# A change to a kernel

A Trainium2 kernel in Tile. Each change is traced through the code before it is run; then its result is given, and at the end why.

## The inputs

From the reference program:

~~~python
D_MODEL = 1024
BATCH = 1
SEQ = 512
DEPTH = 2
GRID_W = 64
HEAD_DIM = 64
N_HEADS_TOTAL = D_MODEL // HEAD_DIM
A_HEADS = N_HEADS_TOTAL // 4
B_Q_HEADS = N_HEADS_TOTAL // 2
B_KV_HEADS = B_Q_HEADS // 4
C_HEADS = N_HEADS_TOTAL // 4
A_WIDTH = A_HEADS * HEAD_DIM
B_Q_WIDTH = B_Q_HEADS * HEAD_DIM
B_KV_WIDTH = B_KV_HEADS * HEAD_DIM
C_WIDTH = C_HEADS * HEAD_DIM
N_BRANCH = 3
IN_SPLIT_SIZES = (A_WIDTH, A_WIDTH, A_WIDTH, B_Q_WIDTH, B_KV_WIDTH, B_KV_WIDTH,
                  C_WIDTH, C_WIDTH, C_WIDTH, N_BRANCH * D_MODEL)
IN_WIDTH = 3 * A_WIDTH + B_Q_WIDTH + 2 * B_KV_WIDTH + 3 * C_WIDTH + N_BRANCH * D_MODEL
A_PATTERNS = ((128, 1), (512, 4), (2048, 16))
C_WIN_ROWS = 8
C_WIN_COLS = 16
Q_BLOCK = 128
ROPE_THETA = 10000.0
D_FF = 3 * D_MODEL
CONV_WIDTH = 3
EPS = 1e-6
NEG_INF = -1e30
kernel_name = 'hybrid_gated_dilated_axial_neighborhood_encoder'
_drawn_inputs = setup_inputs
def setup_inputs(seed: int = 0) -> dict:
    key = jax.random.key(seed)
    ks = jax.random.split(key, 16)
    f32 = jnp.float32
    def nrm(k, shape, scale):
        return jax.random.normal(k, shape, f32) * scale
    kb = jax.random.split(ks[5], 3)
    w_branch = jnp.concatenate([
        nrm(kb[0], (DEPTH, A_WIDTH, D_MODEL), A_WIDTH ** -0.5),
        nrm(kb[1], (DEPTH, B_Q_WIDTH, D_MODEL), B_Q_WIDTH ** -0.5),
        nrm(kb[2], (DEPTH, C_WIDTH, D_MODEL), C_WIDTH ** -0.5)], axis=1)
    return {
        'x': nrm(ks[0], (BATCH, SEQ, D_MODEL), 1.0),
        'w_in': nrm(ks[1], (DEPTH, D_MODEL, IN_WIDTH), D_MODEL ** -0.5),
        'b_gate': nrm(ks[2], (DEPTH, N_BRANCH * D_MODEL), 0.1),
        'qk_gain': 1.0 + nrm(ks[3], (DEPTH, N_BRANCH, 2, HEAD_DIM), 0.05),
        'rel_pos_bias': nrm(ks[4], (DEPTH, C_HEADS, 2 * C_WIN_ROWS - 1, 2 * C_WIN_COLS - 1), 0.5),
        'w_branch': w_branch,
        'w_out': nrm(ks[6], (DEPTH, D_MODEL, D_MODEL), D_MODEL ** -0.5),
        'norm_mix': 1.0 + nrm(ks[7], (DEPTH, D_MODEL), 0.05),
        'norm_ffn': 1.0 + nrm(ks[8], (DEPTH, D_MODEL), 0.05),
        'w_up': nrm(ks[9], (DEPTH, D_MODEL, 2 * D_FF), D_MODEL ** -0.5),
        'conv_w': nrm(ks[10], (DEPTH, CONV_WIDTH, 2 * D_FF), CONV_WIDTH ** -0.5),
        'conv_b': nrm(ks[11], (DEPTH, 2 * D_FF), 0.02),
        'w_down': nrm(ks[12], (DEPTH, D_FF, D_MODEL), D_FF ** -0.5),
    }
def setup_inputs(seed=0):
    import zlib
    import numpy as np
    out = dict(_drawn_inputs(seed))
    spreads = {}
    factors = {'b_gate': 7.395, 'qk_gain': 4.835, 'norm_mix': 3.452}
    for name, (base, spread) in spreads.items():
        noise = np.random.default_rng([zlib.crc32(name.encode()), seed]).standard_normal(out[name].shape)
        drawn = base * np.exp(spread * noise) if base else spread * noise
        out[name] = __import__('jax').numpy.asarray(drawn.astype(out[name].dtype))
    for name, factor in factors.items():
        out[name] = (out[name] * factor).astype(out[name].dtype)
    return out
~~~

## The kernel

This version passes the check below.

~~~python
from contextlib import ExitStack
import numpy as np
import concourse.bacc as bacc
import concourse.bass as bass
import concourse.tile as tile
from concourse import mybir
from concourse.bass_utils import run_bass_kernel_spmd
from concourse._compat import with_exitstack
F32 = mybir.dt.float32
F32R = mybir.dt.float32r
I32 = mybir.dt.int32
AF = mybir.ActivationFunctionType
ALU = mybir.AluOpType
AX = mybir.AxisListType
PSUM = bass.MemoryType.PSUM
SEQ, D, DFF, DEPTH = 512, 1024, 3072, 2
KD = D // 128
KF = DFF // 128
EPS = 1e-6
BIG = 1e30
NSMALL = 3 * 48 + 48 + 24 + 8 + 8
GRID = np.arange(SEQ).reshape(8, 4, 16).transpose(1, 0, 2).reshape(SEQ)
QA, KA, VA = 0, 256, 512
QB, KB, VB = 768, 1280, 1408
QC, KC, VC = 1536, 1792, 2048
GATE = 2304
@with_exitstack
def encoder(
    ctx: ExitStack,
    tc: tile.TileContext,
    xT: bass.AP,
    w: bass.AP,
    small: bass.AP,
    gains: bass.AP,
    rpb: bass.AP,
    bias_a: bass.AP,
    mask_c: bass.AP,
    rope: bass.AP,
    ident_d: bass.AP,
    out: bass.AP,
):
    nc = tc.nc
    pool = lambda name, **kw: ctx.enter_context(tc.tile_pool(name=name, bufs=1, **kw))
    const = pool("const")
    wpool = pool("wpool")
    res = pool("res")
    ps_acc = pool("ps_acc", space=PSUM)
    ps_s = pool("ps_s", space=PSUM)
    uid = [0]
    def nm(s):
        uid[0] += 1
        return f"{s}_{uid[0]}"
    params = const.tile([128, DEPTH, NSMALL], F32, name="params")
    nc.gpsimd.dma_start(out=params, in_=small)
    ident = const.tile([128, 128], F32, name="ident")
    x_all = res.tile([128, KD, SEQ], F32, name="x_all")
    x = [x_all[:, j] for j in range(KD)]
    for a, b in ((0, 1), (1, 2), (2, 4), (4, 8)):
        nc.scalar.dma_start(out=x_all[:, a:b], in_=xT[:, a:b, :])
    nc.gpsimd.dma_start(out=ident, in_=ident_d)
    ones = const.tile([128, 1], F32, name="ones")
    nc.vector.memset(ones, 1.0)
    maskc = const.tile([128, 112], F32, name="maskc")
    nc.gpsimd.dma_start(out=maskc, in_=mask_c)
    granule = [0]
    def next_w():
        i = granule[0]
        granule[0] += 1
        with tc.high_priority(offset=4000):
            src = wpool.tile([128, 512], F32, tag="raw", bufs=4, name=nm("raw"))
            nc.sync.dma_start(out=src, in_=w[i // 2][:, i % 2, :])
            hi = wpool.tile([128, 512], F32R, tag="whi", bufs=3, name=nm("whi"))
            nc.scalar.copy(hi, src)
            lo = wpool.tile([128, 512], F32R, tag="wlo", bufs=3, name=nm("wlo"))
            nc.vector.tensor_tensor(out=lo, in0=src, in1=hi.bitcast(F32), op=ALU.subtract)
        return hi, lo
    def urgent():
        return tc.high_priority(offset=1000)
    def soon():
        return tc.high_priority(offset=1200)
    def mm3(ps, lh, ll, rh, rl, first, last):
        nc.tensor.matmul(ps, lhsT=lh, rhs=rh, start=first, stop=False)
        nc.tensor.matmul(ps, lhsT=lh, rhs=rl, start=False, stop=False)
        nc.tensor.matmul(ps, lhsT=ll, rhs=rh, start=False, stop=last)
    def feature_group(nk, rhs, evac):
        ps = []
        def step(k):
            if k == 0:
                ps.extend(ps_acc.tile([128, 512], F32, tag="acc", bufs=5, name=nm("acc")) for _ in range(4))
            wh, wl = next_w()
            rh, rl = rhs(k)
            for m in range(4):
                s = slice(m * 128, (m + 1) * 128)
                mm3(ps[m], wh[:, s], wl[:, s], rh, rl, k == 0, k == nk - 1)
                if k == nk - 1:
                    with urgent():
                        evac(m, ps[m])
        return [lambda k=k: step(k) for k in range(nk)]
    def token_group(lhs, width, evac):
        ps = []
        per = 512 // width
        def step(g):
            if g == 0:
                ps.extend(ps_acc.tile([128, 512], F32, tag="acc", bufs=5, name=nm("acc")) for _ in range(4))
            wh, wl = next_w()
            for b in range(4):
                t = slice(b * 128, (b + 1) * 128)
                o = ps[b][:, :width]
                for j in range(per):
                    k = g * per + j
                    c = slice(j * width, (j + 1) * width)
                    xh, xl = lhs(k)
                    nc.tensor.matmul(o, lhsT=xh[:, t], rhs=wh[:, c], start=k == 0, stop=False)
                    nc.tensor.matmul(o, lhsT=xh[:, t], rhs=wl[:, c], start=False, stop=False)
                    nc.tensor.matmul(o, lhsT=xl[:, t], rhs=wh[:, c], start=False, stop=k == KD - 1)
                if g == KD // per - 1:
                    with urgent():
                        evac(b, o)
        return [lambda g=g: step(g) for g in range(KD // per)]
    def run(steps):
        for f in steps:
            f()
    def weave(steps, fill, lead=0):
        run(fill[:lead])
        rest, done, n = fill[lead:], 0, len(steps)
        for i, f in enumerate(steps):
            f()
            upto = (i + 1) * len(rest) // n
            run(rest[done:upto])
            done = upto
    def normed(xs, g, tag, p):
        hs, ls = [], []
        for j in range(KD):
            h = p.tile([128, SEQ], F32R, tag=tag, bufs=2 * KD, name=nm("xh"))
            nc.scalar.activation(out=h, in_=xs[j], func=AF.Copy, scale=g[:, j : j + 1])
            l = p.tile([128, SEQ], F32R, tag=tag, bufs=2 * KD, name=nm("xl"))
            nc.vector.scalar_tensor_tensor(
                out=l, in0=xs[j], scalar=g[:, j : j + 1], in1=h.bitcast(F32), op0=ALU.mult, op1=ALU.subtract
            )
            hs.append(h)
            ls.append(l)
        return hs, ls
    def rsqrt_mean(out, ss, n, width, p):
        x = p.tile([128, 32], F32, tag="nx", bufs=2, name=nm("nx"))[:, :width]
        t = p.tile([128, 32], F32, tag="nt", bufs=2, name=nm("nt"))[:, :width]
        guess = out.bitcast(I32)
        nc.vector.tensor_scalar(out=x, in0=ss, scalar1=1.0 / n, scalar2=EPS, op0=ALU.mult, op1=ALU.add)
        nc.vector.tensor_scalar(
            out=guess, in0=x.bitcast(I32), scalar1=1, scalar2=None, op0=ALU.logical_shift_right
        )
        nc.vector.tensor_scalar(out=guess, in0=guess, scalar1=-1, scalar2=0x5F3759DF, op0=ALU.mult, op1=ALU.add)
        for _ in range(3):
            nc.vector.tensor_tensor(out=t, in0=out, in1=out, op=ALU.mult)
            nc.vector.scalar_tensor_tensor(out=t, in0=t, scalar=-0.5, in1=x, op0=ALU.mult, op1=ALU.mult)
            nc.vector.scalar_tensor_tensor(out=out, in0=t, scalar=1.5, in1=out, op0=ALU.add, op1=ALU.mult)
    def rms(xs, p, acc_tag, sq_tag):
        acc = p.tile([128, SEQ], F32, tag=acc_tag, bufs=1, name=nm("ssacc"))
        for j in range(KD):
            if j == 0:
                nc.scalar.activation(out=acc, in_=xs[0], func=AF.Square)
                continue
            sq = p.tile([128, SEQ], F32, tag=sq_tag, bufs=3, name=nm("sq"))
            nc.scalar.activation(out=sq, in_=xs[j], func=AF.Square)
            nc.vector.tensor_tensor(out=acc, in0=acc, in1=sq, op=ALU.add)
        col = const.tile([128, 8], F32, tag="rcol", bufs=2, name=nm("rcol"))
        rb = const.tile([128, SEQ], F32, tag="rb", bufs=1, name=nm("rb"))
        def columns():
            ps = ps_s.tile([128, 512], F32, tag="b", bufs=3, name=nm("ss"))
            for b in range(4):
                nc.tensor.matmul(
                    ps[:, b : b + 1], lhsT=acc[:, b * 128 : (b + 1) * 128], rhs=ones, start=True, stop=True
                )
            rsqrt_mean(col[:, 0:4], ps[:, 0:4], D, 4, const)
        def rows():
            pb = ps_s.tile([128, 512], F32, tag="b", bufs=3, name=nm("rbp"))
            for b in range(4):
                nc.tensor.transpose(pb[:, b * 128 : (b + 1) * 128], col[:, b : b + 1].to_broadcast([128, 128]), ident)
            nc.scalar.copy(rb, pb)
        return columns, rows, col, rb
    for l in range(DEPTH):
        sm = params[:, l]
        cw = sm[:, 0:144].rearrange("p (c t) -> p c t", c=3)
        cb = sm[:, 144:192]
        bg = sm[:, 192:216]
        g_mix = sm[:, 216:224]
        g_ffn = sm[:, 224:232]
        nc.vector.tensor_scalar(out=bg, in0=bg, scalar1=0.5, scalar2=None, op0=ALU.mult)
        with ExitStack() as actx:
            at = actx.enter_context(tc.tile_pool(name=f"att{l}", bufs=1, reuse_waits="tile"))
            xh, xl = normed(x, g_mix, "A", res)
            columns, rows, rcol, rb = rms(x, at, "o", "qT")
            gn = at.tile([128, 3, 2, 2, 64], F32, tag="gn", name=nm("gn"))
            nc.scalar.dma_start(
                out=gn.rearrange("p a b c d -> p (a b c d)"), in_=gains[l : l + 1, :].to_broadcast([128, 768])
            )
            for br, s in ((0, -0.125), (1, 0.125), (2, -0.125)):
                nc.vector.tensor_scalar(
                    out=gn[:, br, 0], in0=gn[:, br, 0], scalar1=s, scalar2=None, op0=ALU.mult
                )
            def rope_table(br):
                raw_t = at.tile([128, 2, 4, 64], F32, tag="tmp", bufs=2, name=nm("rope_raw"))
                nc.scalar.dma_start(out=raw_t, in_=rope[:, br])
                t = at.tile([128, 2, 2, 4, 64], F32, tag="rope", name=nm("rope"))
                for qk in range(2):
                    for cs in range(2):
                        nc.gpsimd.tensor_tensor(
                            out=t[:, qk, cs],
                            in0=raw_t[:, cs],
                            in1=gn[:, br, qk, cs][:, None, :].to_broadcast([128, 4, 64]),
                            op=ALU.mult,
                        )
                return t
            rt_b = rope_table(1)
            merged = [at.tile([128, SEQ], F32, tag="merged", bufs=8, name=nm("mg")) for _ in range(8)]
            lhs = lambda k: (xh[k], xl[k])
            def headnorm(Q, nh, finish):
                ss = at.tile([128, 4, nh], F32, tag="hss", bufs=2, name=nm("hss"))
                r = at.tile([128, 4, nh], F32, tag="rq", bufs=2, name=nm("rq"))
                def step(b):
                    sq = at.tile([128, nh * 64], F32, tag="tmp", bufs=2, name=nm("hsq"))
                    nc.scalar.activation(out=sq, in_=Q[:, b], func=AF.Square)
                    nc.vector.tensor_reduce(
                        out=ss[:, b], in_=sq.rearrange("p (h d) -> p h d", d=64), axis=AX.X, op=ALU.add
                    )
                    if b < 3:
                        return
                    rsqrt_mean(
                        r.rearrange("p b h -> p (b h)"), ss.rearrange("p b h -> p (b h)"), 64, 4 * nh, at
                    )
                    for c in range(4):
                        Qv = Q[:, c].rearrange("p (h d) -> p h d", d=64)
                        nc.vector.tensor_tensor(
                            out=Qv, in0=Qv, in1=r[:, c, :, None].to_broadcast([128, nh, 64]), op=ALU.mult
                        )
                        finish(c)
                return step
            def rotate(Q, table, ns, nh):
                w_ = ns * nh * 64
                m = at.tile([128, 512], F32, tag="tmp", bufs=2, name=nm("m"))
                mv = m[:, :w_].rearrange("p (s h d) -> p s h d", s=ns, d=64)
                Qv = Q.rearrange("p (s h d) -> p s h d", s=ns, d=64)
                for a, b in ((0, 32), (32, 0)):
                    nc.gpsimd.tensor_tensor(
                        out=mv[:, :, :, a : a + 32],
                        in0=Qv[:, :, :, b : b + 32],
                        in1=table(1)[:, :, None, a : a + 32].to_broadcast([128, ns, nh, 32]),
                        op=ALU.mult,
                    )
                nc.vector.tensor_tensor(
                    out=Qv, in0=Qv, in1=table(0)[:, :, None, :].to_broadcast([128, ns, nh, 64]), op=ALU.mult
                )
                nc.vector.tensor_tensor(out=Q, in0=Q, in1=m[:, :w_], op=ALU.add)
            def put_v(v, b, src):
                s = src.rearrange("p (h d) -> p h d", d=64)
                hi = v[:, b, :, 0:64]
                nc.scalar.activation(out=hi, in_=s, func=AF.Copy, scale=rcol[:, b : b + 1])
                nc.vector.scalar_tensor_tensor(
                    out=v[:, b, :, 64:128],
                    in0=s,
                    scalar=rcol[:, b : b + 1],
                    in1=hi.bitcast(F32),
                    op0=ALU.mult,
                    op1=ALU.subtract,
                )
            def turned(Q, c):
                tp = ps_s.tile([128, 512], F32, tag="b", bufs=3, name=nm("tpq"))
                for b in range(4):
                    nc.tensor.transpose(tp[:, b * 128 : (b + 1) * 128], Q[:, b, c : c + 128], ident)
                return tp
            def q_stack(tp, odd):
                qT = at.tile([128, 512], F32R, tag="qT", bufs=3, name=nm("qT"))
                src = tp[64 * odd : 64 * odd + 64, :]
                nc.scalar.copy(qT[0:64], src)
                nc.vector.tensor_tensor(out=qT[64:128], in0=src, in1=qT[0:64].bitcast(F32), op=ALU.subtract)
                return qT
            def k_stack(tp, odd):
                kh = at.tile([128, 512], F32R, tag="kT", bufs=6, name=nm("kh"))
                kl = at.tile([128, 512], F32R, tag="kT", bufs=6, name=nm("kl"))
                src = tp[64 * odd : 64 * odd + 64, :]
                for i in range(2):
                    nc.scalar.copy(kh[64 * i : 64 * i + 64], src)
                for i in range(2):
                    nc.vector.tensor_tensor(
                        out=kl[64 * i : 64 * i + 64], in0=src, in1=kh[0:64].bitcast(F32), op=ALU.subtract
                    )
                return kh, kl
            def scores(hd, b):
                kb = hd["blocks"](b)
                n = 128 * len(kb)
                win = slice(kb[0] * 128, kb[0] * 128 + n)
                qs = slice(b * 128, (b + 1) * 128)
                ps = ps_s.tile([128, 512], F32, tag="b", bufs=3, name=nm("s"))
                s = ps[:, :n]
                kT = hd["kT"]
                nc.tensor.matmul(s, lhsT=hd["qT"][:, qs], rhs=kT[0][:, win], start=True, stop=False)
                nc.tensor.matmul(s, lhsT=hd["qT"][:, qs], rhs=kT[1][:, win], start=False, stop=True)
                m = at.tile([128, 1], F32, tag="m", bufs=4, name=nm("m"))
                den = at.tile([128, 1], F32, tag="den", bufs=4, name=nm("den"))
                rden = at.tile([128, 1], F32, tag="rden", bufs=4, name=nm("rden"))
                p_ = at.tile([128, 512], F32, tag="p", bufs=3, name=nm("p"))
                p = p_[:, :n]
                with soon():
                    if hd["bias"] is None:
                        nc.vector.tensor_reduce(out=m, in_=s, axis=AX.X, op=ALU.max, negate=True)
                        nc.scalar.activation(out=p, in_=s, func=AF.Exp, bias=m, scale=1.0, accum_out=den)
                    else:
                        nc.vector.tensor_tensor_reduce(
                            out=p, in0=s, in1=hd["bias"](b), op0=ALU.add, op1=ALU.min,
                            scale=1.0, scalar=3e38, accum_out=m,
                        )
                        nc.scalar.activation(out=p, in_=p, func=AF.Exp, bias=m, scale=-1.0, accum_out=den)
                with soon():
                    nc.vector.reciprocal(out=rden, in_=den)
                    nc.vector.tensor_scalar(out=p, in0=p, scalar1=rden, scalar2=None, op0=ALU.mult)
                hd["p", b] = p
            def turn(hd, b):
                kb = hd["blocks"](b)
                if b % 2 == 0:
                    for t in ("th", "tl"):
                        hd[t] = at.tile([128, 4, 256], F32R, tag=t, bufs=1, name=nm(t))
                p = hd.pop(("p", b))
                tp = ps_s.tile([128, 512], F32, tag="b", bufs=3, name=nm("tpp"))
                for i in range(len(kb)):
                    nc.tensor.transpose(tp[:, i * 128 : (i + 1) * 128], p[:, i * 128 : (i + 1) * 128], ident)
                v_ = tp[:, : 128 * len(kb)].rearrange("p (k q) -> p k q", q=128)
                sl = (slice(None), slice(kb[0], kb[-1] + 1), slice(b % 2 * 128, b % 2 * 128 + 128))
                with soon():
                    nc.scalar.copy(hd["th"][sl], v_)
                    nc.vector.tensor_tensor(out=hd["tl"][sl], in0=v_, in1=hd["th"][sl].bitcast(F32), op=ALU.subtract)
            def values(hd, b0):
                if b0 == 0:
                    hd["po"] = ps_s.tile([128, 512], F32, tag="b", bufs=3, name=nm("po"))
                both = [set(hd["blocks"](b)) for b in (b0, b0 + 1)]
                keys = sorted(both[0] | both[1], key=lambda k: (not (k in both[0] and k in both[1]), k))
                for i, kk in enumerate(keys):
                    q = slice(0 if kk in both[0] else 128, 256 if kk in both[1] else 128)
                    o = hd["po"][:, b0 * 128 + q.start : b0 * 128 + q.stop]
                    vk = hd["v"][:, kk, hd["vh"], :]
                    nc.tensor.matmul(o, lhsT=vk, rhs=hd["th"][:, kk, q], start=i == 0, stop=False)
                    nc.tensor.matmul(o, lhsT=vk, rhs=hd["tl"][:, kk, q], start=False, stop=i == len(keys) - 1)
                if b0 == 2:
                    po, odd = hd["po"], hd["h"] % 2
                    if odd == 0:
                        hd["o"] = at.tile([128, 512], F32, tag="o", bufs=1, name=nm("o"))
                    o = hd["o"] if odd == 0 else hd["prev"]["o"]
                    t = at.tile([64, 512], F32, tag="tmp", bufs=2, name=nm("osh"))
                    nc.scalar.copy(t, po[64:128, :])
                    nc.vector.tensor_tensor(out=o[64 * odd : 64 * odd + 64, :], in0=po[0:64, :], in1=t, op=ALU.add)
                    if odd:
                        hd["outs"].append(split_o(o))
            def attention(heads, group=1):
                n = 4 * len(heads)
                def prepare(h, what):
                    pair = heads[h : h + 2]
                    if what == "bias":
                        if pair[0]["bias_prep"] is not None:
                            pair[0]["bias"] = pair[0]["bias_prep"]()
                    elif what == "k":
                        if pair[0]["kc"] is None:
                            return
                        tp = turned(pair[0]["K"], pair[0]["kc"])
                        for i in range(2):
                            kT = k_stack(tp, i)
                            for hd in heads[h + i * group : h + i * group + group]:
                                hd["kT"] = kT
                    else:
                        tp = turned(pair[0]["Q"], pair[0]["qc"])
                        for i, hd in enumerate(pair):
                            hd["qT"] = q_stack(tp, i)
                def slot(s):
                    nxt = s // 8 * 8 + 8
                    def first():
                        if s < n:
                            scores(heads[s // 4], s % 4)
                    def second():
                        t = s - 1
                        if t >= 2 and t % 2 == 0:
                            values(heads[(t - 2) // 4], (t - 2) % 4)
                        if 0 <= t < n:
                            turn(heads[t // 4], t % 4)
                        if nxt < n and s % 8 in (4, 6):
                            prepare(nxt // 4, {4: "k", 6: "q"}[s % 8])
                        if s % 4 == 1 and s // 4 + 1 < len(heads):
                            prepare(s // 4 + 1, "bias")
                    return [first, second]
                for a, b in zip(heads, heads[1:]):
                    b["prev"] = a
                steps = [lambda w=w: prepare(0, w) for w in ("bias", "k", "q")]
                for s in range(n + 2):
                    steps += slot(s)
                return steps
            def split_o(o):
                h = at.tile([128, 512], F32R, tag="oT", bufs=8, name=nm("oh"))
                l_ = at.tile([128, 512], F32R, tag="oT", bufs=8, name=nm("ol"))
                nc.scalar.copy(h, o)
                nc.gpsimd.tensor_tensor(out=l_, in0=o, in1=h.bitcast(F32), op=ALU.subtract)
                return h, l_
            def gates(br):
                gs = []
                def evac(g, m, ps):
                    t = at.tile([128, 512], F32, tag="gate", bufs=8, name=nm("gate"))
                    nc.vector.tensor_tensor(out=t, in0=ps, in1=rb, op=ALU.mult)
                    j = br * 8 + g * 4 + m
                    nc.scalar.activation(out=t, in_=t, func=AF.Tanh, bias=bg[:, j : j + 1], scale=0.5)
                    gs.append(t)
                return gs, [feature_group(KD, lhs, lambda m, ps, g=g: evac(g, m, ps)) for g in range(2)]
            def branch_out(os_, n, gs, first):
                def evac(g, m, ps):
                    j = g * 4 + m
                    if first:
                        nc.vector.scalar_tensor_tensor(
                            out=merged[j], in0=gs[j], scalar=1.0, in1=ps, op0=ALU.add, op1=ALU.mult
                        )
                    else:
                        nc.vector.scalar_tensor_tensor(
                            out=gs[j], in0=gs[j], scalar=1.0, in1=ps, op0=ALU.add, op1=ALU.mult
                        )
                        nc.gpsimd.tensor_tensor(out=merged[j], in0=merged[j], in1=gs[j], op=ALU.add)
                r = []
                for g in range(2):
                    r += feature_group(n, lambda k: os_[k], lambda m, ps, g=g: evac(g, m, ps))
                return r
            def copy_q(Q, b, ps):
                if b % 2:
                    nc.vector.tensor_scalar(out=Q, in0=ps, scalar1=rcol[:, b : b + 1], scalar2=None, op0=ALU.mult)
                else:
                    nc.scalar.activation(out=Q, in_=ps, func=AF.Copy, scale=rcol[:, b : b + 1])
            Qc = at.tile([128, 4, 512], F32, tag="Q", bufs=2, name=nm("Qc"))
            def gain_c(b):
                v_ = Qc[:, b].rearrange("p (s h d) -> p s h d", s=2, d=64)
                nc.gpsimd.tensor_tensor(
                    out=v_, in0=v_, in1=gn[:, 2, :, 0][:, :, None, :].to_broadcast([128, 2, 4, 64]), op=ALU.mult
                )
            norm_c = headnorm(Qc, 8, gain_c)
            def ev_c(b, ps):
                copy_q(Qc[:, b], b, ps)
                norm_c(b)
            proj_c = token_group(lhs, 512, ev_c)
            vC = at.tile([128, 4, 4, 128], F32R, tag="vac", bufs=1, name=nm("vC"))
            vB = at.tile([128, 4, 2, 128], F32R, tag="vb", bufs=1, name=nm("vB"))
            Qk = at.tile([128, 4, 128], F32, tag="Qk", bufs=1, name=nm("Qk"))
            norm_k = headnorm(Qk, 2, lambda b: rotate(Qk[:, b], lambda cs: rt_b[:, 1, cs, b][:, None, :], 1, 2))
            def ev_v(b, ps):
                put_v(vC, b, ps[:, 0:256])
                put_v(vB, b, ps[:, 384:512])
                copy_q(Qk[:, b], b, ps[:, 256:384])
                norm_k(b)
            proj_v = token_group(lhs, 512, ev_v)
            def bias_c(h):
                T = at.tile([128, 8, 48], F32, tag="T", bufs=1, name=nm("T"))
                nc.scalar.dma_start(out=T.rearrange("p a u -> p (a u)"), in_=rpb[l, h])
                bc = at.tile([128, 7, 128], F32, tag="bias", bufs=2, name=nm("bc"))
                off = 0
                for u0, nk in ((16, 2), (0, 3), (0, 2)):
                    nc.gpsimd.tensor_tensor(
                        out=bc[:, off : off + nk, :].rearrange("p k (r c) -> p k r c", c=16),
                        in0=maskc[:, off * 16 : (off + nk) * 16]
                        .rearrange("p (k c) -> p k c", c=16)[:, :, None, :]
                        .to_broadcast([128, nk, 8, 16]),
                        in1=T[:, :, u0 : u0 + nk * 16].rearrange("p r (k c) -> p k r c", c=16),
                        op=ALU.subtract,
                    )
                    off += nk
                f = bc.rearrange("p k c -> p (k c)")
                return lambda b: (f[:, 0:256], f[:, 256:640], f[:, 256:640], f[:, 640:896])[b]
            def head(h, Q, qc, K, kc, v, vh, outs, blocks=lambda b: range(4), bias=None, prep=None):
                return dict(
                    h=h, Q=Q, qc=qc, K=K, kc=kc, v=v, vh=vh, outs=outs, blocks=blocks,
                    bias=bias, bias_prep=prep,
                )
            Qb = at.tile([128, 4, 512], F32, tag="Q", bufs=2, name=nm("Qb"))
            norm_b = headnorm(Qb, 8, lambda b: rotate(Qb[:, b], lambda cs: rt_b[:, 0, cs, b][:, None, :], 1, 8))
            def ev_b(b, ps):
                copy_q(Qb[:, b], b, ps)
                norm_b(b)
            proj_b = token_group(lhs, 512, ev_b)
            oC = []
            near = lambda b: range(max(0, b - 1), min(4, b + 2))
            heads_c = [
                head(h, Qc, h * 64, Qc, 256 + h * 64, vC, h, oC, blocks=near, prep=lambda h=h: bias_c(h))
                for h in range(4)
            ]
            gC, gate_c = gates(2)
            run(proj_c[:5] + [columns] + proj_c[5:7] + [rows] + proj_c[7:])
            weave(attention(heads_c), proj_v + proj_b + gate_c[0], lead=7)
            rt_a = {}
            bias_a_ = []
            def prep_a():
                rt_a[0] = rope_table(0)
                for i in range(2):
                    t = at.tile([128, 2, 512], F32, tag="bias", bufs=2, name=nm("bias_a"))
                    nc.scalar.dma_start(out=t, in_=bias_a[:, 2 * i : 2 * i + 2, :])
                    bias_a_.extend((t[:, 0], t[:, 1]))
            Qa = at.tile([128, 4, 512], F32, tag="Q", bufs=2, name=nm("Qa"))
            norm_a = headnorm(Qa, 8, lambda b: rotate(Qa[:, b], lambda cs: rt_a[0][:, :, cs, b], 2, 4))
            def ev_a(b, ps):
                if b == 0:
                    prep_a()
                copy_q(Qa[:, b], b, ps)
                norm_a(b)
            proj_a = token_group(lhs, 512, ev_a)
            oB = []
            heads_b = [head(h, Qb, h * 64, Qk, None if h else 0, vB, h // 4, oB) for h in range(8)]
            gB, gate_b = gates(1)
            weave(
                attention(heads_b, group=4),
                gate_c[1] + branch_out(oC, 2, gC, True) + gate_b[0] + proj_a + gate_b[1],
            )
            vA = at.tile([128, 4, 4, 128], F32R, tag="vac", bufs=1, name=nm("vA"))
            proj_va = token_group(lhs, 256, lambda b, ps: put_v(vA, b, ps))
            oA = []
            heads_a = [
                head(h, Qa, h * 64, Qa, 256 + h * 64, vA, h, oA, bias=lambda b: bias_a_[b]) for h in range(4)
            ]
            gA, gate_a = gates(0)
            fill = proj_va + branch_out(oB, 4, gB, False) + gate_a[0] + gate_a[1]
            weave(attention(heads_a), fill[:-2], lead=2)
            run(fill[-2:])
            run(branch_out(oA, 2, gA, False))
            mh, ml = [], []
            for j in range(8):
                h_ = res.tile([128, 512], F32R, tag="A", bufs=16, name=nm("mh"))
                nc.scalar.activation(out=h_, in_=merged[j], func=AF.Copy, scale=0.5)
                l_ = res.tile([128, 512], F32R, tag="A", bufs=16, name=nm("ml"))
                nc.vector.scalar_tensor_tensor(
                    out=l_, in0=merged[j], scalar=0.5, in1=h_.bitcast(F32), op0=ALU.mult, op1=ALU.subtract
                )
                mh.append(h_)
                ml.append(l_)
        with ExitStack() as fctx:
            ff = fctx.enter_context(tc.tile_pool(name=f"ffn{l}", bufs=1, reuse_waits="tile"))
            xm = [ff.tile([128, SEQ], F32, tag="xm", bufs=8, name=nm("xm")) for _ in range(8)]
            nat = lambda a: a.rearrange("p (b r c) -> p r b c", b=4, r=8)
            strip = lambda a: a.rearrange("p (r b c) -> p b r c", b=4, r=8)
            def ev_out(g, m, ps):
                j = g * 4 + m
                nc.vector.tensor_tensor(
                    out=xm[j].rearrange("p (r b c) -> p r b c", b=4, r=8),
                    in0=ps.rearrange("p (r b c) -> p r b c", b=4, r=8),
                    in1=nat(x[j]),
                    op=ALU.add,
                )
            for g in range(2):
                run(feature_group(KD, lambda k: (nat(mh[k]), nat(ml[k])), lambda m, ps, g=g: ev_out(g, m, ps)))
            yh, yl = normed(xm, g_ffn, "xg2", ff)
            columns, rows, _, rb2 = rms(xm, ff, "ssacc", "us")
            for half in range(2):
                gh, gl = [], []
                for grp in range(6):
                    cur = {}
                    def ev_up(m, ps, grp=grp):
                        j = half * 12 + grp * 2 + m % 2 + (24 if m >= 2 else 0)
                        us = ff.tile([128, SEQ], F32, tag="us", bufs=3, name=nm("us"))
                        nc.vector.tensor_tensor(out=us, in0=ps, in1=rb2, op=ALU.mult)
                        t = ff.tile([128, SEQ], F32, tag="cv", bufs=5, name=nm("cv"))
                        nc.scalar.activation(
                            out=t, in_=us, func=AF.Identity, scale=cw[:, 1, j : j + 1], bias=cb[:, j : j + 1]
                        )
                        nc.vector.scalar_tensor_tensor(
                            out=t[:, 1:], in0=us[:, : SEQ - 1], scalar=cw[:, 0, j : j + 1], in1=t[:, 1:],
                            op0=ALU.mult, op1=ALU.add,
                        )
                        nc.vector.scalar_tensor_tensor(
                            out=t[:, : SEQ - 1], in0=us[:, 1:], scalar=cw[:, 2, j : j + 1], in1=t[:, : SEQ - 1],
                            op0=ALU.mult, op1=ALU.add,
                        )
                        if m < 2:
                            nc.scalar.activation(out=t, in_=t, func=AF.Gelu_apprx_tanh)
                            cur[m] = t
                        else:
                            u = cur[m - 2]
                            nc.vector.tensor_tensor(out=u, in0=u, in1=t, op=ALU.mult)
                            h_ = ff.tile([128, SEQ], F32R, tag="g", bufs=24, name=nm("gh"))
                            nc.scalar.copy(h_, u)
                            l_ = ff.tile([128, SEQ], F32R, tag="g", bufs=24, name=nm("gl"))
                            nc.vector.tensor_tensor(out=l_, in0=u, in1=h_.bitcast(F32), op=ALU.subtract)
                            gh.append(h_)
                            gl.append(l_)
                    steps = feature_group(KD, lambda k: (yh[k], yl[k]), ev_up)
                    if half == 0 and grp == 0:
                        steps = steps[:5] + [columns] + steps[5:7] + [rows] + steps[7:]
                    run(steps)
                def ev_down(g, m, ps):
                    j = g * 4 + m
                    if half == 0:
                        nc.vector.tensor_tensor(out=xm[j], in0=ps, in1=xm[j], op=ALU.add)
                    else:
                        nc.vector.tensor_tensor(
                            out=x[j].rearrange("p (b r c) -> p b r c", b=4, r=8),
                            in0=ps.rearrange("p (b r c) -> p b r c", b=4, r=8),
                            in1=strip(xm[j]),
                            op=ALU.add,
                        )
                        if l == DEPTH - 1:
                            nc.sync.dma_start(out=out[:, j, :], in_=x[j])
                view = (lambda a: a) if half == 0 else strip
                for g in range(2):
                    run(
                        feature_group(
                            12, lambda k: (view(gh[k]), view(gl[k])), lambda m, ps, g=g: ev_down(g, m, ps)
                        )
                    )
def feature_granules(wm, cols, rows):
    return [wm[r * 128 : (r + 1) * 128][:, cols] for r in rows]
def lay_weights(w_in, w_branch, w_out, w_up, w_down):
    gs = []
    c = lambda a, n: np.arange(a, a + n)
    for l in range(DEPTH):
        wi, wb, wo, wu, wd = w_in[l], w_branch[l], w_out[l], w_up[l], w_down[l]
        k8 = range(8)
        def gate(br, g):
            gs.extend(feature_granules(wi, c(GATE + br * D + g * 512, 512), k8))
        def branch(r0, n):
            for g in range(2):
                gs.extend(feature_granules(wb, c(g * 512, 512), range(r0, r0 + n)))
        gs += feature_granules(wi, np.concatenate([c(QC, 256), c(KC, 256)]), k8)
        gs += feature_granules(wi, np.concatenate([c(VC, 256), c(KB, 128), c(VB, 128)]), k8)
        gs += feature_granules(wi, c(QB, 512), k8)
        gate(2, 0)
        gate(2, 1)
        branch(6, 2)
        gate(1, 0)
        gs += feature_granules(wi, np.concatenate([c(QA, 256), c(KA, 256)]), k8)
        gate(1, 1)
        va = feature_granules(wi, c(VA, 256), k8)
        gs += [np.concatenate([va[2 * i], va[2 * i + 1]], axis=1) for i in range(4)]
        branch(2, 4)
        gate(0, 0)
        gate(0, 1)
        branch(0, 2)
        for g in range(2):
            gs.extend(feature_granules(wo, c(g * 512, 512), k8))
        for half in range(2):
            for grp in range(6):
                j = (half * 12 + grp * 2) * 128
                gs += feature_granules(wu, np.concatenate([c(j, 256), c(DFF + j, 256)]), k8)
            for g in range(2):
                gs += feature_granules(wd, c(g * 512, 512), range(half * 12, half * 12 + 12))
    n = len(gs)
    o = np.empty((n // 2, 128, 2, 512), gs[0].dtype)
    for i, a in enumerate(gs):
        o[i // 2, :, i % 2] = a
    return o
def tables():
    t = GRID
    d = np.abs(t[:, None] - t[None, :])
    n = (d <= 64).astype(np.int64) + ((d <= 256) & (d % 4 == 0)) + (d % 16 == 0)
    b = np.where(n > 0, -np.log(np.maximum(n, 1)), BIG).astype(np.float32)
    bias_a = np.ascontiguousarray(b.reshape(4, 128, SEQ).transpose(1, 0, 2))
    i = np.arange(128) % 16
    parts = []
    for blk, lo, n_ in ((0, 0, 2), (1, 0, 3), (3, 2, 2)):
        q = blk * 16 + i
        start = np.clip(q - 8, 0, 48)[:, None]
        kc = (lo * 16 + np.arange(n_ * 16))[None, :]
        parts.append(np.where((kc >= start) & (kc < start + 16), 0.0, BIG))
    mask_c = np.concatenate(parts, axis=1).astype(np.float32)
    def angles(pos, dim):
        inv = np.float32(10000.0) ** (-np.arange(0, dim, 2, dtype=np.float32) / np.float32(dim))
        return pos.astype(np.float32)[:, None] * inv.astype(np.float32)[None, :]
    a1 = angles(t, 64)
    a2 = np.concatenate([angles(t // 64, 32), angles(t % 64, 32)], axis=1)
    rope = np.empty((2, 2, SEQ, 64), np.float32)
    for j, a in enumerate((a1, a2)):
        cs, sn = np.cos(a.astype(np.float64)), np.sin(a.astype(np.float64))
        rope[j, 0] = np.concatenate([cs, cs], axis=1)
        rope[j, 1] = np.concatenate([-sn, sn], axis=1)
    rope = np.ascontiguousarray(rope.reshape(2, 2, 4, 128, 64).transpose(3, 0, 1, 2, 4))
    return bias_a, mask_c, rope, np.eye(128, dtype=np.float32)
def kernel(x, w_in, b_gate, qk_gain, rel_pos_bias, w_branch, w_out, norm_mix, norm_ffn, w_up, conv_w, conv_b, w_down):
    x, w_in, b_gate, qk_gain, rel_pos_bias, w_branch, w_out, norm_mix, norm_ffn, w_up, conv_w, conv_b, w_down = (
        np.asarray(a)
        for a in (
            x, w_in, b_gate, qk_gain, rel_pos_bias, w_branch, w_out, norm_mix, norm_ffn, w_up, conv_w, conv_b, w_down,
        )
    )
    bias_a, mask_c, rope, ident = tables()
    xT = np.ascontiguousarray(x[0].T[:, GRID].reshape(KD, 128, SEQ).transpose(1, 0, 2))
    per = lambda a: a.reshape(a.shape[0], -1, 128).transpose(2, 0, 1)
    small = np.ascontiguousarray(
        np.concatenate(
            [
                per(conv_w.reshape(DEPTH, -1)),
                per(conv_b),
                per(b_gate),
                per(norm_mix),
                per(norm_ffn),
            ],
            axis=2,
        )
    )
    swapped = np.concatenate([qk_gain[..., 32:], qk_gain[..., :32]], axis=-1)
    gains = np.ascontiguousarray(np.stack([qk_gain, swapped], axis=3).reshape(DEPTH, 768))
    r, i = np.arange(128)[:, None] // 16, np.arange(128)[:, None] % 16
    kr, u = np.arange(384)[None, :] // 48, np.arange(384)[None, :] % 48
    rpb = rel_pos_bias[:, :, kr - r + 7, np.clip(u - i - 1, 0, 30)]
    ins = {
        "xT": xT,
        "w": lay_weights(w_in, w_branch, w_out, w_up, w_down),
        "small": small,
        "gains": gains,
        "rpb": np.ascontiguousarray(rpb),
        "bias_a": bias_a,
        "mask_c": mask_c,
        "rope": rope,
        "ident_d": ident,
    }
    nc = bacc.Bacc("TRN2", target_bir_lowering=False, num_devices=1)
    args = {
        k: nc.dram_tensor(k, a.shape, mybir.dt.from_np(a.dtype), kind="ExternalInput").ap() for k, a in ins.items()
    }
    args["out"] = nc.dram_tensor("out", (128, KD, SEQ), F32, kind="ExternalOutput").ap()
    with tile.TileContext(nc) as tc:
        encoder(tc, **args)
    r = run_bass_kernel_spmd(nc, [ins], core_ids=[0])
    y = r.results[0]["out"].transpose(1, 0, 2).reshape(D, SEQ)
    res = np.empty((1, SEQ, D), y.dtype)
    res[0, GRID, :] = y.T
    return res
~~~

## The check

Each version is built for the chip and then run in the instruction-level simulator with its race detector on. The run must end, and the outputs must be finite and agree with the reference within bounds. A version can fail by a data race, a semaphore race, a deadlock, NaN or inf, wrong values, a read of memory that it has not written, or a refusal by the build. The simulator fills memory that was never written with NaN and refuses most reads of bytes that still belong to an earlier tile. Tile gives a tile its slot at its first write; tiles of one tag take their slots in the order in which the code first writes them, while other ready work may be reordered; a deadlock over slots is found when the kernel is built.

## Change 1, to the kernel above

~~~diff
--- before.py
+++ after.py
@@ -51,15 +51,18 @@
         uid[0] += 1
         return f"{s}_{uid[0]}"
     params = const.tile([128, DEPTH, NSMALL], F32, name="params")
-    nc.gpsimd.dma_start(out=params, in_=small)
+    nc.scalar.dma_start(out=params, in_=small)
     ident = const.tile([128, 128], F32, name="ident")
     x_all = res.tile([128, KD, SEQ], F32, name="x_all")
     x = [x_all[:, j] for j in range(KD)]
-    for a, b in ((0, 1), (1, 2), (2, 4), (4, 8)):
-        nc.scalar.dma_start(out=x_all[:, a:b], in_=xT[:, a:b, :])
     nc.gpsimd.dma_start(out=ident, in_=ident_d)
     ones = const.tile([128, 1], F32, name="ones")
     nc.vector.memset(ones, 1.0)
+    zeros = const.tile([128, SEQ], F32R, name="zeros", tag="rb", bufs=1)
+    nc.vector.memset(zeros.bitcast(F32), 0.0)
+    idle = ps_s.tile([128, 512], F32, tag="b", bufs=3, name="idle")
+    for _ in range(9):
+        nc.tensor.matmul(idle, lhsT=zeros[:, 0:128], rhs=zeros, start=True, stop=True)
     maskc = const.tile([128, 112], F32, name="maskc")
     nc.gpsimd.dma_start(out=maskc, in_=mask_c)
     granule = [0]
@@ -68,6 +71,8 @@
         granule[0] += 1
         with tc.high_priority(offset=4000):
             src = wpool.tile([128, 512], F32, tag="raw", bufs=4, name=nm("raw"))
+            if i < KD:
+                nc.sync.dma_start(out=x_all[:, i], in_=xT[:, i, :])
             nc.sync.dma_start(out=src, in_=w[i // 2][:, i % 2, :])
             hi = wpool.tile([128, 512], F32R, tag="whi", bufs=3, name=nm("whi"))
             nc.scalar.copy(hi, src)
@@ -535,13 +540,10 @@
             def ev_out(g, m, ps):
                 j = g * 4 + m
                 nc.vector.tensor_tensor(
-                    out=xm[j].rearrange("p (r b c) -> p r b c", b=4, r=8),
-                    in0=ps.rearrange("p (r b c) -> p r b c", b=4, r=8),
-                    in1=nat(x[j]),
-                    op=ALU.add,
+                    out=xm[j].rearrange("p (r b c) -> p r b c", b=4, r=8), in0=nat(ps), in1=nat(x[j]), op=ALU.add
                 )
             for g in range(2):
-                run(feature_group(KD, lambda k: (nat(mh[k]), nat(ml[k])), lambda m, ps, g=g: ev_out(g, m, ps)))
+                run(feature_group(KD, lambda k: (mh[k], ml[k]), lambda m, ps, g=g: ev_out(g, m, ps)))
             yh, yl = normed(xm, g_ffn, "xg2", ff)
             columns, rows, _, rb2 = rms(xm, ff, "ssacc", "us")
             for half in range(2):
@@ -587,17 +589,16 @@
                     else:
                         nc.vector.tensor_tensor(
                             out=x[j].rearrange("p (b r c) -> p b r c", b=4, r=8),
-                            in0=ps.rearrange("p (b r c) -> p b r c", b=4, r=8),
+                            in0=strip(ps),
                             in1=strip(xm[j]),
                             op=ALU.add,
                         )
                         if l == DEPTH - 1:
                             nc.sync.dma_start(out=out[:, j, :], in_=x[j])
-                view = (lambda a: a) if half == 0 else strip
                 for g in range(2):
                     run(
                         feature_group(
-                            12, lambda k: (view(gh[k]), view(gl[k])), lambda m, ps, g=g: ev_down(g, m, ps)
+                            12, lambda k: (gh[k], gl[k]), lambda m, ps, g=g: ev_down(g, m, ps)
                         )
                     )
 def feature_granules(wm, cols, rows):
~~~

### Trace

1. Hunks in order.
 - Prologue, `params`: its load moves from the gpsimd queue to the scalar queue.
 - Prologue, `x_all`: the loop of four scalar-queue loads over (0,1), (1,2), (2,4), (4,8) is removed.
 - Prologue, new instructions: `zeros` [128, 512] F32R in `const`, tag "rb"; a VectorE memset through a F32 bitcast; `idle` in `ps_s`, tag "b"; nine matmuls.
 - `next_w`: for `i < KD` a sync-queue load of `x_all[:, i]` is added before the weight load.
 - `ev_out`: `in0` becomes `nat(ps)`, and the w_out matmuls take `mh[k], ml[k]` unpermuted.
 - `ev_down`: half 1 reads `strip(ps)`; the `view` permutation of `gh`, `gl` is dropped.

2. The `params` load. The tile is still written once, before `bg` is halved in place and before `g_mix` is read. Issuing it from ScalarE is an ordinary load, and the dependence is on the tile and not on the queue. Tile generates the wait from that write to the readers. Closed.

3. `zeros` and tag "rb". The later tenant is `rb = const.tile([128, SEQ], F32, tag="rb", bufs=1)`. Both are 512 × 4 = 2048 bytes per partition, so `const` does not grow. `zeros` is first written by the memset in the prologue; `rb` is first written by `nc.scalar.copy(rb, pb)` in `rows()`. The last reader of `zeros` is the ninth idle matmul, and nothing those matmuls need depends on `rb`. The slot can be handed on without a cycle.

4. `idle` and the banks. Tag "b" has 3 slots and tag "acc" has 5, so all 8 banks were already taken and the sum stays 8. Output [128, 512] fp32 is 2048 bytes, exactly one bank, and the moving operand has 512 columns, the limit. Each of the nine matmuls has `start=True`, so each overwrites the bank, and nobody reads it. The next tenants of the slot start their own groups with `start=True` or with a transpose, so the stale written-bits are cleared over the bank.
 Is an F32R operand written through a F32 bitcast allowed? The value 0.0 is the same in either reading. Whether the builder checks the producer's dtype is not shown by the printed lines, so this remains a small open risk and no finding.

5. The moved load of x: who writes `x_all` before its first read? The removed lines were the only writers of `x_all` in the prologue. The remaining writers are the new line in `next_w`, `nc.sync.dma_start(out=x_all[:, i], in_=xT[:, i, :])`, and, much later, `out=x[j].rearrange(...)` in `ev_down` at half 1.
 The question is when `next_w` is first called. Its only callers are `step` in `feature_group` and `step` in `token_group`. Both functions return lists of lambdas, so building `proj_c = token_group(lhs, 512, ev_c)` calls nothing. The first call comes at `run(proj_c[:5] + [columns] + ...)`.

6. The first reads, layer 0, in code order. After `bg` is scaled, the layer body runs `xh, xl = normed(x, g_mix, "A", res)`. That is an eager loop: for j = 0, `nc.scalar.activation(out=h, in_=xs[j], func=AF.Copy, ...)` reads `x_all[:, 0]`, then a VectorE op reads it again; j = 4 and j = 7 do the same. Next `rms(x, at, "o", "qT")` reads all eight slices with AF.Square, also eagerly; only `columns` and `rows` are deferred.
 At that point `granule[0]` is 0 and not one byte of `x_all` has been written. `next_w` with i = 0 comes after `rope_table(1)`, the definition of `merged` and the building of `proj_c`; i = 7 comes at `proj_c[7]`.

7. Can the priority lift repair the order? The new load sits in `tc.high_priority(offset=4000)`. Priority picks among instructions that are ready. Dependences are recorded as each instruction is traced, from the access history of the tile. When the activation for j = 0 is traced, the history of `x_all` has no write, so no read-after-write edge exists. When the load for i = 0 is traced afterwards, the history already holds reads of the same bytes, so the load becomes a write after read and must wait for them. The lift therefore cannot move the load ahead of the readers; the recorded edge orders it the wrong way round.
 The Trainium skill states that engines run unsynchronised except through semaphores, and nothing here makes ScalarE wait for xT's data.

8. What those reads meet. `x_all` is the only tile of its own tag in `res`, and it has no earlier write. The tile gets its slot only at its first write, so the readers of step 6 refer to a tile that has no content and, in code order, no slot yet. If the reads do run, they find never-written memory filled with NaN, which `xh`, `xl` and the sums would carry into every product. If the build notices first, the complaint would have the same root: a read of an unwritten tile. A slot wait that never ends is a less direct form of the same fault.

9. Layer 1 for comparison. By then `granule[0]` is far above 8, so no x load is issued, and `x` was written by `ev_down` at half 1. The read in layer 1 is properly ordered; the fault is confined to layer 0.

10. `ev_out`. `mh` columns are in grid order (b r c), so `ps` now is too. `nat(ps)` walks r, b, c over that layout; `out` is `xm[j]` split as (r b c) and walked r, b, c; `nat(x[j])` walks the same. With r = 1, b = 2, c = 3, the source is column 2·128 + 1·16 + 3 = 275 and the destination is 1·64 + 2·16 + 3 = 99, which is natural order. The values agree with the former permuted rhs. VectorE has one PSUM input and one SBUF input here, so the one-PSUM-input rule holds.

11. `ev_down`. `gh`, `gl` are in natural order (r b c), so `ps` at half 1 is natural; `strip(ps)` walks b, r, c, the same as `strip(xm[j])`, and the output is `x[j]` split as (b r c). Half 0 adds natural to natural. No mismatch.

12. Weighing. The permutation hunks, the banks and the "rb" slot hold. The moved load of x is the certain fault, and it is met at the first normalisation of layer 0 on every schedule: a read before any write of that tile. NaN values would be a consequence, a dtype refusal on `zeros` only a possibility. The forecast is failure by a read of memory that was never written.

Verdict before the run: it reads memory that it has not written, or goes out of bounds (chance of passing: 4 in 100).

### Result

The version read memory that it had not written, or went out of bounds.

~~~text
RuntimeError: Attempt to read data for sbuf tensor x_all_73 (id: 8) accessed memory that's uninitialized
~~~

## Trying a fix

Steps 5 to 8 found this. The tensor named in the message, `x_all_73` (id 8), is `x_all`; `normed` and `rms` read it before `next_w` traces its loads. The repair must trace all `KD` loads before layer 0, which leaves them on the sync queue.

~~~diff
--- before.py
+++ after.py
@@ -56,4 +56,7 @@
     x_all = res.tile([128, KD, SEQ], F32, name="x_all")
     x = [x_all[:, j] for j in range(KD)]
+    with tc.high_priority(offset=4000):
+        for i in range(KD):
+            nc.sync.dma_start(out=x_all[:, i], in_=xT[:, i, :])
     nc.gpsimd.dma_start(out=ident, in_=ident_d)
     ones = const.tile([128, 1], F32, name="ones")
@@ -72,6 +75,4 @@
         with tc.high_priority(offset=4000):
             src = wpool.tile([128, 512], F32, tag="raw", bufs=4, name=nm("raw"))
-            if i < KD:
-                nc.sync.dma_start(out=x_all[:, i], in_=xT[:, i, :])
             nc.sync.dma_start(out=src, in_=w[i // 2][:, i % 2, :])
             hi = wpool.tile([128, 512], F32R, tag="whi", bufs=3, name=nm("whi"))
~~~

Eight slice loads now precede every read of `x_all` in traced order, so each reader waits for its slice. They need only the slot of `x_all`, and sit ahead of the weight loads on the sync queue, so no slot cycle arises there. No memory is added. What remains is a hidden second fault: the F32R `zeros` written through a F32 bitcast, or the slot handed from `zeros` to `rb`. Both look sound, so a pass is likely. Chance of passing: 88 in 100.

The patched version passed the check.

The run confirms that tracing the eight slice loads before layer 0 cures the fault; the patched version was not run on a chip. The position "ahead of the weight loads" is likely from equal offsets and earlier tracing, but the run does not show it. The patch gives up the alternation of x and weight loads in `next_w`. The "must" before this run is stricter than the rule: each slice's load has only to be traced before that slice's first read in layer 0's `normed`. The other hunks passed together; none was tested alone.

## Why change 1 failed

The rule comes from the language's per-instruction tracking of tile accesses: a read depends on the writes already traced, so a load traced after it can at most become a write after read. Before the change, the four scalar-queue loads in the prologue stood ahead of both eager readers.

A chip would be harmed: by the code, nothing makes layer 0's normalisation wait for the data of xT, so it would compute on whatever SBUF held (not run).

The trace in hindsight. Steps 5 to 7 decided it.

Step 8 is false in part: its "in code order, no slot yet" did not keep the reads from running. The build complaint and the slot wait that it left open did not occur. The program was built, and the simulator met the read at a tile that had an address. Step 8 also expected that reads which run would carry NaN into every product; the simulator refused the read instead.

The doubt in step 4 about the F32 bitcast of `zeros` is settled for this check: the patched version keeps those lines and passes. It also keeps the `nat(ps)` and `strip(ps)` evacuations, in agreement with steps 10 and 11.

To carry over. When a load moves into a helper that runs from deferred closures, find the actual call that loads each part of the tile and compare it with the first read of those bytes; a priority lift does not move a write ahead of a read of the same bytes traced before it.
